# A change to a kernel

A Trainium2 kernel in raw Bass. Each change is traced through the code before it is run; then its result is given, and at the end why.

## The inputs

From the reference program:

~~~python
D_MODEL = 1024
BATCH = 1
SEQ = 256
DEPTH = 2
HEAD_DIM = 64
N_DIFF_HEADS = 4
DIFF_V_DIM = 2 * HEAD_DIM
DIFF_QK = N_DIFF_HEADS * 2 * HEAD_DIM
DIFF_WIDTH = N_DIFF_HEADS * DIFF_V_DIM
N_FOX_HEADS = 8
FOX_WIDTH = N_FOX_HEADS * HEAD_DIM
N_BUCKETS = 32
MAX_DISTANCE = 128
Q_BLOCK = 128
N_KEYS = 128
N_EXPERTS = N_KEYS * N_KEYS
PEER_HEADS = 8
PEER_TOPK = 16
PEER_QDIM = 256
PEER_HALF = PEER_QDIM // 2
TOKEN_BLOCK = 128
EPS = 1e-6
IN_SIZES = (DIFF_QK, DIFF_QK, DIFF_WIDTH, FOX_WIDTH, FOX_WIDTH, FOX_WIDTH, N_FOX_HEADS, D_MODEL, D_MODEL)
IN_WIDTH = sum(IN_SIZES)
CTX_LEN = 256
GRID_W = 64
N_MOD = 9
D_FF = 2816
FNET_GROUPS = 4
FNET_GROUP_DIM = 128
FNET_DIM = FNET_GROUPS * FNET_GROUP_DIM
NA_HEADS = 8
NA_HEAD_DIM = 64
NA_DIM = NA_HEADS * NA_HEAD_DIM
NA_KH = 8
NA_KW = 16
AB_IN_DIM = FNET_DIM + 3 * NA_DIM
AB_OUT_DIM = FNET_DIM + NA_DIM
MLA_HEADS = 8
MLA_NOPE = 128
MLA_ROPE = 64
MLA_V = 128
MLA_Q_RANK = 384
MLA_KV_RANK = 128
ROPE_BASE = 10000.0
def setup_inputs(seed=0):
    out = dict(first_inputs(seed))
    for name, value in second_inputs(seed + 1).items():
        if name != "x":
            out[name + "_2"] = value
    return out
def setup_inputs(seed=0):
    import zlib
    import numpy as np
    out = dict(_drawn_inputs(seed))
    spreads = {}
    factors = {'b_forget': 2.676,
     'diff_subln_g': 4.432,
     'norm2_g': 6.366,
     'final_norm_g': 2.815,
     'norm_g_2': 8.0,
     'ab_rpb_2': 8.0,
     'mla_g_q_2': 8.0,
     'mla_g_kv_2': 26.296,
     'final_g_2': 7.883}
    for name, (base, spread) in spreads.items():
        noise = np.random.default_rng([zlib.crc32(name.encode()), seed]).standard_normal(out[name].shape)
        drawn = base * np.exp(spread * noise) if base else spread * noise
        out[name] = __import__('jax').numpy.asarray(drawn.astype(out[name].dtype))
    for name, factor in factors.items():
        out[name] = (out[name] * factor).astype(out[name].dtype)
    return out
~~~

## The kernel

This version passes the check below. Parts that the changes do not touch are left out, as marked.

~~~python
import math
from contextlib import ExitStack
import numpy as np
import concourse.bass as bass
from concourse import mybir
F32 = mybir.dt.float32
F32R = mybir.dt.float32r
U32 = mybir.dt.uint32
ALU = mybir.AluOpType
ACT = mybir.ActivationFunctionType
AX = mybir.AxisListType.X
P = 128
D = 1024
KD = D // P
S = 256
NB = S // P
# ... lines 17 to 19 left out
NH = 8
# ... lines 21 to 45 left out
for _L in range(DEPTH):
    PLAN += [(f"{n}{_L}", f"{n}{_L}", c, False) for n, c in (
        ("vv", 8), ("dq", 4), ("dk", 4), ("fq", 4), ("fk", 4), ("gt", 16), ("mo", 8), ("ou", 8), ("wq", 16))]
# ... lines 49 to 103 left out
    for L in range(DEPTH):
        last = [-1] * (PR + 2)
# ... lines 106 to 115 left out
    Q, s = p // 4, p % 4
    if Q == QUADS // 2:
        return False
    if Q == QUADS - 1:
        return s % 2 == 0
    if L == 0:
        return s != 1 if Q < QUADS // 2 and Q % 2 == 0 else s % 2 == 0
    return s % 2 == 0 if Q < QUADS // 2 or Q % 2 == 0 else s == 2
def pe_sums(L, p):
    return sum(on_pe(0, i) for i in range(PAIRS * L)) + sum(on_pe(L, i) for i in range(p))
def dve_sums(L, p):
    return PAIRS * L + p - pe_sums(L, p)
def route_at(b, h):
    return PH * b + h
def scored_at(b, h):
    return 2 * b + h if h < EARLY_HEADS else 2 * h + b
def program(nc, io, place):
    with ExitStack() as ctx:
        sem = lambda name: ctx.enter_context(nc.semaphore(name))
        def sb(stack, name, shape, dt=F32):
            return stack.enter_context(nc.sbuf_tensor(name, shape, dt))
        bank = [ctx.enter_context(nc.psum_tensor(f"bank{i}", [P, 512], F32)) for i in range(8)]
        first, raw_before, split_before, order = {}, {}, {}, []
        n_raw = n_split = 0
        for name, src, n, split in PLAN:
            first[name], raw_before[name], split_before[name] = len(order), n_raw, n_split
            for t in range(n):
# ... lines 143 to 148 stand in the diff
        unit_done = sem("unit_done")
        n_sq, n_tok, n_tr, n_eva, n_evd, t_ready = (sem(n) for n in (
            "norm_squares", "norm_scaled", "norm_transposed", "norm_evac_low", "norm_evac_high", "t_ready"))
        pj_ev, v_eva, v_evd = sem("proj_evac"), sem("v_evac_act"), sem("v_evac_dve")
        ff_mm, fg_d, fg_a, cum_mm, cT_ev = (sem(n) for n in (
            "forget_mm", "forget_dve", "forget_act", "cumsum_mm", "cumsum_evac"))
        lam_d, lam_a = sem("lambda_dve"), sem("lambda_act")
        ada_full = [sem(f"ada_full{i}") for i in range(4)]
        silu_done, ada_used, mod_d = sem("cond_silu"), sem("ada_used"), sem("mods_dve")
        a_lg, a_mt, a_ex, a_rc, a_wt, a_tr, a_cp, a_pv, a_out = (sem(n) for n in (
            "att_logits", "att_max", "att_exp", "att_recip", "att_weights", "att_transposed", "att_copied",
            "att_values", "att_out"))
        ds_sq, ds_r, ds_n, ds_tr, dT_ev = (sem(n) for n in (
            "subln_squares", "subln_rstd", "subln_scaled", "subln_transposed", "subln_evac"))
        sig_done, mg_d, ou_first, xo = sem("gate_sigmoid"), sem("merge_dve"), sem("out_first_block"), sem("x_after_attention")
        c_rows = sem("forget_rows")
        vv_first, wq_half, wq_half_ev = sem("v_first_block"), sem("query_first_block"), sem("query_first_block_evac")
        wq_ev, sc_mm, sc_ev = sem("query_evac"), sem("scores_mm"), sem("scores_evac")
        rt, rt_fin, rt_exp, idx_ready = sem("route_dve"), sem("route_gates"), sem("route_exp"), sem("idx_ready")
        pair_full = [sem(f"pair_full{i}") for i in range(PR + 2)]
        dots_done, gelu_done, w_done, dg_done, vp_done, vd_done, xg = (sem(n) for n in (
            "dots_done", "gelu_done", "weights_done", "diag_done", "sums_pe", "sums_dve", "x_after_peer"))
        c_sq, c_st, c_rs, c_ap, c_hd = (sem(n) for n in (
            "ctx_squares", "ctx_stat", "ctx_rstd", "ctx_applied", "ctx_h"))
        c_sg, c_gt, c_f, c_res = (sem(n) for n in ("ctx_sigmoid", "ctx_gated", "ctx_f", "ctx_residual"))
        ab_ev, ab_v, ab_f1, ab_f1c, ab_f2, ab_y = (sem(n) for n in (
            "ab_evac", "ab_v_evac", "fft_channels", "fft_channels_evac", "fft_tokens", "fft_evac"))
        kv_ev, kv_d = sem("ctx_kv_evac"), sem("ctx_kv_normed")
        warm_src = sem("idle_matmul_source")
# ... lines 178 to 184 left out
        hT = sb(ctx, "hT", [P, KD, S])
# ... lines 186 to 194 left out
        qkT = sb(block1, "qkT", [P, 24, S])
        xc = sb(block1, "xc", [P, KD, S])
        x = sb(block1, "x", [P, NB, D])
        one = {n: sb(block1, n + "_sb", list(io[n].shape)) for n in (
            "norm1_g", "norm2_g", "final_norm_g", "subln_g", "lam", "keysT", "iota16")}
        biases = sb(block1, "biases", [P, 2 * D])
        one["relb"] = biases[:, 0:4 * S].rearrange("p (h t) -> p h t", t=S)
        one["causal"] = biases[:, 4 * S:5 * S]
        one["tri"] = biases[:, 5 * S:7 * S].rearrange("p (b t) -> p b t", t=S)
        one["w_ff"] = biases[:, 1792:1920].rearrange("p (l k h) -> p l k h", l=DEPTH, k=KD)
        fg = biases[:, 1920:1984].rearrange("p (a t) -> p a t", a=4)
        one["b_forget"] = biases[:, 1984:2000].rearrange("p (l h) -> p l h", l=DEPTH)
# ... lines 207 to 238 left out
        sc0 = qkT[:, 16:24, :].rearrange("p h (two n) -> p h two n", two=2)
# ... lines 240 to 242 left out
        cT = oneh[0:NH, :, :, :].rearrange("p a b c -> p (a b c)")[:, 0:S]
        f_c = qkT
        x_warm, tdft_tile = qkT[:, 23, :], keep["tdft"][:, 0, 0, :]
# ... lines 246 to 256 left out
        def mm_unit(pe, name, t, out, act_T):
            w = slot(pe, name, t)
            for k in range(KD):
                last = pe.matmul(out, w[:, k * P:(k + 1) * P], act_T[:, k, :], start=(k == 0), stop=(k == KD - 1))
            last.then_inc(unit_done, 1)
# ... lines 262 to 268 left out
        def att_copy(act, J, nt, tb0):
# ... lines 270 to 272 left out
            act.activation(pt[:, J % 2, 0:nt * P], bank[tb0 + J % 2][:, 0:nt * P], ACT.Copy).then_inc(a_cp, 1)
# ... lines 274 to 295 left out
                src = pr[:, J % 2, cols] if biased else bank[lb + J % 2][:, cols]
                last = act.activation(pr[:, J % 2, cols], src, ACT.Exp, bias=stat[:, J % 2, m:m + 1],
                                      scale=-1.0 if biased else 1.0, accum_out=stat[:, J % 2, 4 + m:5 + m])
            last.then_inc(a_ex, 1)
        def att_weights(dve, J, g, nk, mix=None):
            dve.wait_ge(a_ex, J + 1)
            rc = stat[:, J % 2, 8:8 + g]
            dve.reciprocal(rc, stat[:, J % 2, 4:4 + g]).then_inc(a_rc, 1)
            dve.wait_ge(a_rc, 2 * J + 1)
            p0 = pr[:, J % 2, 0:nk]
            p1 = pr[:, J % 2, nk:2 * nk] if g == 2 else None
            if mix is not None:
                dve.tensor_scalar(p1, p1, rc[:, 1:2], mix, ALU.mult, ALU.mult).then_inc(a_rc, 1)
                dve.wait_ge(a_rc, 2 * J + 2)
                dve.scalar_tensor_tensor(out=p0, in0=p0, scalar=rc[:, 0:1], in1=p1, op0=ALU.mult,
                                         op1=ALU.add).then_inc(a_wt, 1)
            elif g == 2:
                dve.tensor_scalar(p0, p0, rc[:, 0:1], None, ALU.mult).then_inc(a_rc, 1)
                dve.tensor_scalar(p1, p1, rc[:, 1:2], None, ALU.mult).then_inc(a_wt, 1)
            else:
                dve.sem_inc(a_rc, 1)
                dve.tensor_scalar(p0, p0, rc[:, 0:1], None, ALU.mult).then_inc(a_wt, 1)
        def sync(sp):
            for b in range(NB):
                sp.dma_start(x[:, b, :], io["x"][:, b, :]).then_inc(x_in[b], 16)
            for u, (row, split, value) in enumerate(order):
# ... lines 322 to 328 stand in the diff
                if u >= RING:
# ... lines 330 to 336 stand in the diff
            if i == PR:
                return att[:, :, :, :].rearrange("p a b c -> p (a b c)")
            return biases[:, :] if L else ctxKV[:, :]
        def spare_read(eng, i):
            p = last_in(0, i)
            if on_pe(0, p):
                eng.wait_ge(vp_done, pe_sums(0, p) + 1)
            else:
                eng.wait_ge(vd_done, dve_sums(0, p) + 1)
        def gpsimd(pool):
            for L in range(DEPTH):
                if L:
                    pool.wait_ge(xg, 4 * L)
                else:
                    for b in range(NB):
                        pool.wait_ge(x_in[b], 16)
                for i, (layer, t, _) in enumerate(ADA[L]):
                    u = ADA_AT[L] + i
                    if i >= 4:
                        pool.wait_ge(ada_used, ada_products(u - 3))
                    pool.dma_start(ada_w[u % 4], io["ada"][layer * NMOD * KD + t]).then_inc(ada_full[u % 4], 16)
                for p in range(PAIRS):
                    N, b = PAIRS * L + p, p // SLOTS
                    if p % TOPK == 0:
                        pool.wait_ge(idx_ready, 16 * L + p // TOPK + 1)
                    place_, _, before = PLACES[N]
                    if before < 0 and place_ >= PR - 1:
                        pool.wait_ge(unit_done, used(f"ou{L}", 7))
                    if before >= 0:
                        if on_pe(L, before):
                            pool.wait_ge(vp_done, pe_sums(L, before) + 1)
                        else:
                            pool.wait_ge(vd_done, dve_sums(L, before) + 1)
                    pool.indirect_dma_start(
                        out=pair_at(L, place_), out_offset=None, in_=io[f"expert_uv{L}"],
                        in_offset=bass.IndirectOffsetOnAxis(ap=idx[:, b, p % SLOTS:p % SLOTS + 1], axis=0)
                    ).then_inc(pair_full[place_], 16)
            late_loads(pool)
        def pair_rows(eng, L, p, v):
            place_, turn, _ = PLACES[PAIRS * L + p]
            eng.wait_ge(pair_full[place_], 16 * turn)
            return pair_at(L, place_)[:, v * D:(v + 1) * D]
        def pe_transposes(pe, z, b):
            if z % 2:
                pe.wait_ge(xo, 4 * (z // 2) + 2 * b + 2)
            else:
                pe.wait_ge(n_tok, z + b + 1)
            src = x[:, b, :] if z % 2 else n_place(z, b)
            for c in range(2):
                for k in range(4):
                    last = pe.transpose(bank[n_bank(z, b) + c][:, k * P:(k + 1) * P],
                                        src[:, (c * 4 + k) * P:(c * 4 + k + 1) * P], ident[:])
                last.then_inc(n_tr, 1)
# ... lines 390 to 403 stand in the diff
            return 2 * hp if m else 20 + hp
        def pe_filler(pe, L, f):
            name, t = (f"fq{L}", f) if f < 4 else (f"fk{L}", f - 4) if f < 8 else (f"gt{L}", f - 8)
            if f >= 2:
                pe.wait_ge(pj_ev, 32 * L + 8 + f - 1)
            if f == 3:
                pe.wait_ge(cT_ev, L + 1)
            mm_unit(pe, name, t, bank[6 + f % 2][:, 0:S], hT)
        def pe_logits1(pe, L, n):
            J = JOBS1[L] + n
            b = n // 4 % 2
            nk = (b + 1) * P
            if J >= 2:
                pe.wait_ge(a_ex, J - 1)
            if n < 8:
                hh = n % 4
                if n == 0:
                    pe.wait_ge(pj_ev, 32 * L + 8)
                    pe.wait_ge(fg_d, 6 * L + 2)
                for m in range(2):
                    last = pe.matmul(bank[J % 2][:, m * nk:(m + 1) * nk], qkT[:, 2 * hh + m, b * P:(b + 1) * P],
                                     qkT[:, 16 + hh, 0:nk], start=True, stop=True)
            else:
                hp = n % 4
                pe.wait_ge(pj_ev, 32 * L + 12 + hp + 1)
                pe.wait_ge(c_rows, 64 * (L + 1))
                for m in range(2):
                    last = pe.matmul(bank[J % 2][:, m * nk:(m + 1) * nk], qkT[:, 8 + 2 * hp + m, b * P:(b + 1) * P],
                                     qkT[:, fox_k(hp, m), 0:nk], start=True, stop=True)
# ... lines 433 to 461 left out
        def pe_scores(pe, L, h, b):
# ... lines 463 to 468 left out
            for c in range(2):
                last = pe.matmul(score_bank(b, h)[:, c * P:(c + 1) * P], qkT[:, 2 * h + c, b * P:(b + 1) * P],
                                 one["keysT"][:, L, c, :], start=True, stop=True)
            last.then_inc(sc_mm, 1)
        def pe_out(pe, L, b, ks):
            for k in ks:
# ... lines 475 to 480 left out
                if b:
                    last.then_inc(unit_done, 1)
            if b == 0:
                last.then_inc(ou_first, 1)
        def pe_query_half(pe, L, t, b):
# ... lines 486 to 496 left out
            for k in range(KD):
                last = pe.matmul(bank[4 + t % 2][:, b * P:(b + 1) * P], w[:, k * P:(k + 1) * P], hT[:, k, b * P:(b + 1) * P],
                                 start=(k == 0), stop=(k == KD - 1))
            last.then_inc(unit_done if b else wq_half, 1)
# ... lines 501 to 517 left out
        def pe_ffn_ctx(pe, F, n_in, n_out):
            for j in range(UPS):
# ... lines 520 to 524 left out
                if j < 44:
                    mm_unit(pe, f"cup{F}", j, bank[2 + 2 * (m % 3) + j % 2][:, 0:S], hT)
                yield
            res = (0, 2, 3)[F]
            for j in range(TAIL):
                if j < 22:
# ... lines 531 to 539 left out
                    last.then_inc(unit_done, 1)
# ... lines 541 to 549 left out
        def pe_ab(pe):
            u, q, y = f_c[:, 0:4, :], f_c[:, 4:12, :], f_c[:, 12:20, :]
            for j in range(AB_STEPS):
                if j < 12:
# ... lines 554 to 557 left out
                    mm_unit(pe, "cabi", j, bank[4 + j % 2][:, 0:S], hT)
# ... lines 559 to 572 left out
                if 0 <= i < 4:
# ... lines 574 to 576 left out
                    for kk in range(2):
                        for b in range(NB):
                            last = pe.matmul(bank[6 + b][:, :], hT[:, 2 * i + kk, b * P:(b + 1) * P],
                                             w[:, kk * 512:(kk + 1) * 512], start=(i == 0 and kk == 0), stop=(i == 3 and kk == 1))
                    last.then_inc(unit_done, 1)
# ... lines 582 to 605 left out
                if 0 <= st < 8:
# ... lines 607 to 610 left out
                    mm_unit(pe, "cabo", st, bank[4 + st % 2][:, 0:S], y)
# ... lines 612 to 623 left out
        def pe_ctx_kv(pe):
            pe.wait_ge(c_hd, 40)
            for t in range(2):
                mm_unit(pe, "ckv", t, bank[4 + t][:, 0:S], hT)
                yield
            pe.wait_ge(kv_ev, 3)
            pe.matmul(bank[6][:, 0:S], ones[:, 2, :], gs[:, 2, :], start=True, stop=True).then_inc(c_st, 1)
            yield
        def pe_ctx(pe, L):
            if L == 0:
                yield from pe_first_norm(pe, 0)
                yield from pe_ffn_ctx(pe, 0, 0, 1)
                yield from pe_ab(pe)
            else:
                yield from pe_first_norm(pe, 2)
                yield from pe_ffn_ctx(pe, 1, 2, 3)
                yield from pe_ffn_ctx(pe, 2, 3, 4)
                yield from pe_ctx_kv(pe)
        def pe_idle(pe, src, n):
            for _ in range(n):
                pe.matmul(bank[7][:, 0:S], src[:, 0:P], src, start=True, stop=True)
        def tensor(pe):
            pe.wait_ge(warm_src, 1)
            pe_idle(pe, x_warm, 16)
            pe.wait_ge(early_in, 48)
            for L in range(DEPTH):
                z = 2 * L
                if L == 0:
                    pe_transposes(pe, 0, 0)
                    pe_normed(pe, 0, 0)
                pe_v(pe, L, 0, range(V_EARLY if L else 0, KD))
                pe_transposes(pe, z, 1)
# ... lines 656 to 671 stand in the diff
                for n in range(17):
                    if n < 16:
                        if n != 8:
                            pe_logits1(pe, L, n)
                        for _ in range(1 if n < 8 or n >= 14 else 2):
                            pe_filler(pe, L, f)
                            f += 1
                        if n == 8:
                            pe_logits1(pe, L, n)
                    else:
                        pe_filler(pe, L, f)
                    if n == 2:
                        pe.wait_ge(fg_d, 6 * L + 6)
                        pe.wait_ge(pj_ev, 32 * L + 8 + f - 1)
                        for b in range(NB):
                            last = pe.matmul(bank[6 + f % 2][0:NH, S:2 * S], fg[:, 3, b * NH:(b + 1) * NH], one["tri"][:, b, :],
                                             start=(b == 0), stop=(b == NB - 1))
                        last.then_inc(cum_mm, 1)
                    if n >= 1:
                        att_weights_pe(pe, JOBS1[L] + n - 1, tiles1(n - 1), 2)
                    if n >= 2:
                        pe_values1(pe, L, n - 2)
                pe_filler(pe, L, 23)
                for b in range(NB):
                    pe.wait_ge(ds_n, 2 * L + b + 1)
                    pe.wait_ge(pj_ev, 32 * L + 31 + b)
# ... lines 698 to 703 left out
                for st in range(KD):
# ... lines 705 to 711 left out
                    last.then_inc(unit_done, 1)
# ... lines 713 to 726 left out
                for h in range(PH):
                    for t in (2 * h, 2 * h + 1):
                        if t < 2 * EARLY_HEADS:
                            pe_query_half(pe, L, t, 1)
                        else:
                            pe.wait_ge(wq_ev, 16 * L + t - 1)
                            mm_unit(pe, f"wq{L}", t, bank[4 + t % 2][:, 0:S], hT)
# ... lines 734 to 773 left out
        def act_norm_evac(act, z, gain, blocks=range(NB), halves=1):
            for b in blocks:
                for c in range(halves):
                    act.wait_ge(n_tr, 4 * z + 2 * b + c + 1)
                    for k in range(4 * c, 4 * c + 4):
                        last = act.activation(hT[:, k, b * P:(b + 1) * P], bank[n_bank(z, b) + c][:, k % 4 * P:(k % 4 + 1) * P],
                                              ACT.Copy, scale=gain[:, k:k + 1])
                    last.then_inc(n_evd if c else n_eva, 1)
        def act_two_heads(act, dst, bk):
            for m in range(2):
                last = act.activation(dst[:, m, :], bk, ACT.Copy, scale=half[:, m:m + 1])
            return last
        def act_filler(act, L, f):
            bk = bank[6 + f % 2][:, 0:S]
            if f < 4:
                act.wait_ge(unit_done, used(f"fq{L}", f))
                for m in range(2):
                    last = act.activation(qkT[:, 8 + 2 * f + m, :], bk, ACT.Identity, bias=half[:, 3 + m:4 + m],
                                          scale=half[:, m:m + 1])
                last.then_inc(pj_ev, 1)
            elif f < 8:
                act.wait_ge(unit_done, used(f"fk{L}", f - 4))
                for m in range(2):
                    last = act.activation(qkT[:, fox_k(f - 4, m), :], bk, ACT.Identity, bias=half[:, 7 + m:8 + m],
                                          scale=half[:, 5 + m:6 + m])
                last.then_inc(pj_ev, 1)
            else:
                act.wait_ge(unit_done, used(f"gt{L}", f - 8))
                act.activation(gateT[:, f - 8, :], bk, ACT.Copy).then_inc(pj_ev, 1)
# ... lines 803 to 807 left out
        def act_pair(act, L, p):
# ... lines 809 to 815 left out
            act.activation(wts[:, one_], gel[:, one_], ACT.Copy, scale=gates[:, b, p % SLOTS:p % SLOTS + 1]).then_inc(w_done, 1)
            if on_pe(L, p):
# ... lines 818 to 821 left out
                act.activation(dg[:, k % AHEAD, :], ident[:], ACT.Copy, scale=wts[:, one_]).then_inc(dg_done, 1)
# ... lines 823 to 835 left out
        def act_h_ctx(act, n, k):
            L, j = ((0, 0), (0, 1), (0, 2), (1, 0), (1, 1))[n]
            act.wait_ge(c_ap, 8 * n + k + 1)
            act.activation(hT[:, k, :], hT[:, k, :], ACT.Identity, bias=mods[:, L, 3 * j * KD + k, CTX:CTX + 1]
# ... lines 840 to 856 left out
        def act_ffn_ctx(act, F, n_out):
            for j in range(UPS):
                if j % 2 == 0 and j:
                    m = j // 2 - 1
                    act.wait_ge(unit_done, used(f"cup{F}", 2 * m))
# ... lines 862 to 877 left out
        def act_ab_evac(act, t, bk, u, q, kT):
            if t < 4:
                last = act.activation(u[:, t, :], bk, ACT.Copy)
            elif t < 8:
                last = act_two_heads(act, q[:, 2 * (t - 4):2 * (t - 4) + 2, :], bk)
            else:
                last = act.activation(kT[:, t - 8, :], bk, ACT.Copy)
            last.then_inc(ab_ev, 1)
        def act_fft_channels(act, s, g):
# ... lines 887 to 891 left out
            act.activation(pr[:, g % 2, :], bank[g % 2 + (0 if s else 2)][:, :], ACT.Copy).then_inc(ab_f1c, 1)
        def act_ab(act):
            u, q, y = f_c[:, 0:4, :], f_c[:, 4:12, :], f_c[:, 12:20, :]
            for j in range(AB_STEPS):
                t = j - 1
                if 0 <= t < 12:
                    act.wait_ge(unit_done, used("cabi", t))
# ... lines 899 to 904 left out
                if 0 <= g < 4:
                    act.wait_ge(ab_f2, g + 1)
                    act.activation(y[:, g, :], bank[6 + g % 2][:, 0:S], ACT.Copy).then_inc(ab_y, 1)
                if j == 16:
                    act.wait_ge(unit_done, used("cabv", 3))
                    for b in range(NB):
                        act.activation(ctxV[:, b, :], bank[6 + b][:, :], ACT.Copy).then_inc(ab_v, 1)
                for n in ab_jobs(j, 6):
                    J = JOBS_CTX + n
                    act.wait_ge(a_pv, J + 1)
                    act.activation(y[:, 4 + n % 4, n // 4 * P:(n // 4 + 1) * P], bank[4 + J % 2][:, 0:P], ACT.Copy
# ... lines 916 to 923 left out
        def act_ctx_kv(act):
            yield
            act.wait_ge(unit_done, used("ckv", 0))
            act.activation(ckr[:, 0, S:2 * S], bank[4][:, 0:S], ACT.Copy).then_inc(kv_ev, 1)
            yield
            act.wait_ge(unit_done, used("ckv", 1))
            act.activation(ckr[:, 1, S:2 * S], bank[5][:, 0:S], ACT.Copy).then_inc(kv_ev, 1)
# ... lines 931 to 945 left out
        def act_condition_in(act):
            for i in range(2):
                act.dma_start(cond[i], io["cond"][i]).then_inc(cond_in, 16)
        def act_condition(act, L):
            act.wait_ge(cond_in, 32 * (L + 1))
            for i in range(2):
                act.activation(cond[i], cond[i], ACT.Silu).then_inc(silu_done, 1)
        def scalar(act):
            for L in range(DEPTH):
                z = 2 * L
                if L == 0:
                    act.dma_start(keep["half"][:], io["half"]).then_inc(early_in, 16)
                    act.dma_start(keep["ident"][:], io["ident"]).then_inc(early_in, 16)
                    act.dma_start(one["norm1_g"][:], io["norm1_g"]).then_inc(early_in, 16)
                    act.wait_ge(early_in, 48)
                    act.activation(stat[:, 0, 12:13], half[:, 2:3], ACT.Sqrt)
                    act_norm_squares(act, z)
                    act_condition_in(act)
                else:
                    act_norm_squares(act, z, [1])
                act_norm_evac(act, z, one["norm1_g"][:, L], range(min(L, 1), NB))
                if L == 0:
                    act_condition(act, 0)
                for b in range(NB):
                    act.wait_ge(*((unit_done, used(f"vv{L}", 7)) if b else (vv_first, L + 1)))
                    act.activation(v_tok[:, b, 512:1024], bank[4 + 2 * b + 1][:, :], ACT.Copy).then_inc(v_eva, 1)
# ... lines 972 to 980 stand in the diff
                act.activation(fg[:, 2, :], fg[:, 1, :], ACT.Exp).then_inc(fg_a, 1)
                f = 0
                for n in range(17):
                    if n < 16:
                        nk = (n // 4 % 2 + 1) * P
                        if n != 8:
                            att_exp(act, JOBS1[L] + n, 2, nk, True)
                        for _ in range(1 if n < 8 or n >= 14 else 2):
                            act_filler(act, L, f)
                            f += 1
                        if n == 8:
                            att_exp(act, JOBS1[L] + n, 2, nk, True)
                        if n == 3:
                            act.wait_ge(cT_ev, L + 1)
                            act.wait_ge(pj_ev, 32 * L + 12)
                            for m in range(2):
                                act.dma_start(qkT[CROW[m]:CROW[m] + 1, 8 + m:16:2, :], cT[m:NH:2, :]).then_inc(c_rows, 16)
                        if n == 7:
                            act.wait_ge(pj_ev, 32 * L + 16)
                            for m in range(2):
                                act.dma_start(qkT[CROW[m] + 1:CROW[m] + 2, fox_k(0, m):fox_k(0, m) + (7 if m else 4):1 + m, :],
                                              cT[m:NH:2, :]).then_inc(c_rows, 16)
                    else:
                        act_filler(act, L, f)
                    if n == 0:
                        act.wait_ge(fg_d, 6 * L + 5)
                        act.activation(fg[:, 1, :], fg[:, 2, :], ACT.Ln).then_inc(fg_a, 1)
                    if n == 2:
                        act.wait_ge(cum_mm, L + 1)
                        act.activation(cT[:, :], bank[6 + f % 2][0:NH, S:2 * S], ACT.Copy).then_inc(cT_ev, 1)
# ... lines 1011 to 1016 left out
                for b in range(NB):
                    act.wait_ge(ds_tr, 2 * L + b + 1)
                    act.activation(dT[:, :, b * P:(b + 1) * P], bank[6 + b][:, :].rearrange("p (h t) -> p h t", h=ND),
                                   ACT.Copy, scale=lamb[:, 6:7]).then_inc(dT_ev, 1)
                act.wait_ge(pj_ev, 32 * L + 32)
# ... lines 1022 to 1025 left out
                act.wait_ge(unit_done, used(f"mo{L}", 7))
                act.dma_start(g2row, io["norm2_rows"][L]).then_inc(row_in, 16)
                act.activation(stat[:, 0, 12:13], half[:, 2:3], ACT.Sqrt)
                act_norm_evac(act, z + 1, one["norm2_g"][:, L], [0])
                act_norm_squares(act, z + 1, [0])
                for t in range(2 * EARLY_HEADS):
# ... lines 1032 to 1035 left out
                    act.activation(qkT[:, t, 0:P], bank[4 + t % 2][:, 0:P], ACT.Copy).then_inc(wq_half_ev, 1)
                    if t == 2:
                        act_norm_evac(act, z + 1, one["norm2_g"][:, L], [1])
                    if t % 2:
                        act_scores(act, L, t // 2, 0)
                for h in range(PH):
                    for t in (2 * h, 2 * h + 1):
                        act.wait_ge(unit_done, used(f"wq{L}", t))
                        cols = slice(P if t < 2 * EARLY_HEADS else 0, S)
                        act.activation(qkT[:, t, cols], bank[4 + t % 2][:, cols], ACT.Copy).then_inc(wq_ev, 1)
# ... lines 1046 to 1080 left out
            act_norm_evac(act, 2 * DEPTH, one["final_norm_g"][:, :], [1])
            act_second(act)
        def act_scores(act, L, h, b):
# ... lines 1084 to 1088 left out
            act.activation((sc0, sc1)[b][:, h, :, :], score_bank(b, h)[:, 0:S].rearrange("p (c n) -> p c n", c=2), ACT.Copy,
# ... lines 1090 to 1096 left out
        def next_gain(L):
            return one["norm1_g"][:, L + 1] if L + 1 < DEPTH else one["final_norm_g"][:, :]
        def dve_norm_evac(dve, z, gain, blocks=range(NB)):
            for b in blocks:
                dve.wait_ge(n_tr, 4 * z + 2 * b + 2)
                dve.tensor_tensor(hT[:, 4:8, b * P:(b + 1) * P], bank[n_bank(z, b) + 1][:, :].rearrange("p (k t) -> p k t", k=4),
# ... lines 1103 to 1203 left out
        def dve_route_third(dve, L, b, h):
# ... lines 1205 to 1212 left out
            dve.tensor_tensor(oneh[:], bf2[:].unsqueeze(3).to_broadcast(full),
                              one["iota16"][:, :].unsqueeze(1).unsqueeze(1).to_broadcast(full), ALU.is_equal).then_inc(rt, 1)
# ... lines 1215 to 1281 left out
        def dve_apply_ctx(dve, n, ks):
            L, j = ((0, 0), (0, 1), (0, 2), (1, 0), (1, 1))[n]
            for k in ks:
                dve.scalar_tensor_tensor(out=hT[:, k, :], in0=xc[:, k, :], scalar=gA[:, L, j, k, CTX:CTX + 1], in1=rs[:, 0, :],
# ... lines 1286 to 1290 left out
        def dve_residual_ctx(dve, R, m):
            L, j, name, t = ((0, 0, "cdn0", last_unit(m)), (0, 1, "cabo", m), (0, 2, "cdn1", last_unit(m)),
                             (1, 0, "cdn2", last_unit(m)))[R]
            dve.wait_ge(unit_done, used(name, t))
# ... lines 1295 to 1306 left out
        def dve_ffn_ctx(dve, F, n_out):
            R = (0, 2, 3)[F]
            for j in range(UPS + TAIL):
                if j % 2 == 0 and 4 <= j <= 46:
# ... lines 1311 to 1314 left out
                    dve.wait_ge(unit_done, used(f"cup{F}", 2 * m + 1))
# ... lines 1316 to 1349 left out
            else:
                yield from dve_first_norm(dve, 2)
                yield from dve_ffn_ctx(dve, 1, 3)
                yield from dve_ffn_ctx(dve, 2, 4)
                yield from dve_ctx_kv(dve)
        def vector(dve):
            dve.memset(x_warm, 0.0).then_inc(warm_src, 1)
            for L in range(DEPTH):
                z = 2 * L
                dve_at[0] = 0
                dve_norm_scale(dve, z, range(min(L, 1), NB))
                if L == 0:
                    dve.wait_ge(early_in, 48)
                dve_norm_evac(dve, z, one["norm1_g"][:, L], range(min(L, 1), NB))
                dve.wait_ge(silu_done, 2 * (L + 1))
                for b in range(NB):
                    dve_ada(dve, L, 5 + 2 * L)
                    dve.wait_ge(*((unit_done, used(f"vv{L}", 7)) if b else (vv_first, L + 1)))
                    dve.tensor_copy(v_tok[:, b, 0:512], bank[4 + 2 * b][:, :]).then_inc(v_evd, 1)
                dve_ada(dve, L, 5)
                dve.wait_ge(const_in, CONSTS)
                lm = one["lam"]
                for i in range(2):
                    dve.tensor_tensor(lprod[:, i, :], lm[:, L, 2 * i, :], lm[:, L, 2 * i + 1, :], ALU.mult).then_inc(lam_d, 1)
                dve.wait_ge(lam_d, 6 * L + 2)
                dve.tensor_reduce(lamb[:, 0:2], lprod, AX, ALU.add).then_inc(lam_d, 1)
# ... lines 1376 to 1382 stand in the diff
                dve.wait_ge(fg_d, 6 * L + 3)
                dve.tensor_tensor(az, az, z_, ALU.min).then_inc(fg_d, 1)
                dve.wait_ge(lam_a, L + 1)
                dve.tensor_tensor(lamb[:, 4:5], lamb[:, 3:4], lamb[:, 2:3], ALU.subtract).then_inc(lam_d, 1)
                dve.wait_ge(lam_d, 6 * L + 4)
                dve.tensor_scalar(lamb[:, 5:6], lamb[:, 4:5], -lam_init(L), None, ALU.add).then_inc(lam_d, 1)
                dve.tensor_scalar(lamb[:, 6:7], one["subln_g"][:, L:L + 1], 1.0 - lam_init(L), None, ALU.mult).then_inc(lam_d, 1)
                dve.wait_ge(lam_d, 6 * L + 6)
                for n in range(18):
                    if n < 16:
                        nk = (n // 4 % 2 + 1) * P
                        if n < 8:
                            att_biased_max(dve, JOBS1[L] + n, 2, nk, one["relb"][:, n % 4, S - nk:S])
                        else:
                            att_biased_max(dve, JOBS1[L] + n, 2, nk, one["causal"][:, S - nk:S])
                        if n == 0:
                            dve.wait_ge(fg_a, 2 * L + 1)
                            dve.tensor_scalar(ez, ez, 1.0, None, ALU.add).then_inc(fg_d, 1)
                        if n == 1:
                            dve.wait_ge(fg_a, 2 * L + 2)
                            dve.scalar_tensor_tensor(out=ls, in0=z_, scalar=0.0, in1=az, op0=ALU.min,
                                                     op1=ALU.subtract).then_inc(fg_d, 1)
                        dve_ada(dve, L, 1)
                        att_weights(dve, JOBS1[L] + n, 2, nk, lamb[:, 5:6] if n < 8 else None)
                    if n >= 2:
                        dve_out1(dve, L, n - 2)
# ... lines 1409 to 1414 left out
                for st in range(KD):
                    bk, other = bank[st % 4], pt[:, st % 2, 0:S]
                    dve.wait_ge(unit_done, used(f"mo{L}", st))
# ... lines 1418 to 1426 left out
                for b in range(NB):
                    if b:
                        dve.wait_ge(unit_done, used(f"ou{L}", 7))
# ... lines 1430 to 1434 left out
                    dve_norm_evac(dve, z + 1, one["norm2_g"][:, L], [b])
# ... lines 1436 to 1461 left out
            dve_norm_evac(dve, 2 * DEPTH, one["final_norm_g"][:, :], [1])
# ... lines 1463 to 1484 left out
        def store(sp):
            for i in (0, 2):
                sp.wait_ge(l_a, i + 1)
                sp.dma_start(io["out"][:, 2 * i:2 * i + 2, :], h2[:, 2 * i:2 * i + 2, :]).then_inc(stored, 16)
            sp.wait_ge(stored, 16 * 4)
# ... lines 1490 to 1507 left out
        def act_lat_square(act, n, k):
# ... lines 1509 to 1512 left out
            act.activation(sqb[:, k % 4, :], hT[:, k, :], ACT.Square).then_inc(l_sq, 1)
        def act_lat_high(act, n, k):
            L, j = NORMS[n]
            if k == 0:
                act.wait_ge(mod_d, 4 if n >= 4 else 3 if n >= 1 else 2)
                act.activation(high[n][:, :, S:SX], mods[:, L, 3 * j * KD:(3 * j + 1) * KD, LAT:LAT + 1].to_broadcast([P, KD, 2]),
                               ACT.Copy).then_inc(l_sh, 1)
            if n:
                act.wait_ge(l_res, 8 * (n - 1) + k + 1)
            act.activation(high[n][:, k, 0:S], hT[:, k, :], ACT.Copy, scale=gA[:, L, j, k, LAT:LAT + 1]).then_inc(l_h, 1)
        def dve_lat_low(dve, n, k):
# ... lines 1524 to 1532 left out
            dve.scalar_tensor_tensor(out=low[n][:, k, 0:S], in0=hT[:, k, :], scalar=gA[:, L, j, k, LAT:LAT + 1],
# ... lines 1534 to 1543 left out
        def dve_residual(dve, R, m):
# ... lines 1545 to 1550 left out
            dve.scalar_tensor_tensor(out=hT[:, m, :], in0=src[:, 0:S],
                                     scalar=mods[:, L, (3 * j + 2) * KD + m, LAT:LAT + 1], in1=hT[:, m, :], op0=ALU.mult,
                                     op1=ALU.add).then_inc(l_res, 1)
        def act_high(act, s):
# ... lines 1555 to 1558 left out
            act.activation(wr[:, s % SPLIT, :], ring[:, u % RING, :], ACT.Copy).then_inc(w_high, 1)
# ... lines 1560 to 1614 left out
        def act_ffn(act, F):
            n, s0 = FFN_NORM[F], S0[F]
            def f_high(m):
                act.wait_ge(l_f, KF * F + m + 1)
                act.activation(fr[:, m, :], ft[:, m % 2, :], ACT.Copy).then_inc(l_fr, 1)
# ... lines 1620 to 1633 left out
            for d in range(23):
                if d == 2:
                    act.activation(stat[:, 0, 12:13], half[:, 2:3], ACT.Sqrt)
                for m in range(KD):
                    if last_unit(m) + 1 == d:
# ... lines 1639 to 1641 left out
                        if F == 3:
                            act.activation(h2[:, m, :], hT[:, m, :], ACT.Copy, scale=late["final_g"][:, m:m + 1]).then_inc(l_fin, 1)
# ... lines 1644 to 1773 left out
        def act_lat_ab(act):
            act_lat_root(act, 1)
            for t in range(16):
# ... lines 1777 to 1779 left out
                if 4 <= t < 8:
# ... lines 1781 to 1783 left out
                    last = act_two_heads(act, lab_q[:, 2 * (t - 4):2 * (t - 4) + 2, :], whole)
# ... lines 1785 to 1788 left out
            for b in range(NB):
                act.wait_ge(ab_vt, b + 1)
                act.activation(lab_v[:, b, :], bank[4 + b][:, :], ACT.Copy).then_inc(ab_v, 1)
            for n in range(18):
# ... lines 1793 to 1796 left out
                if n >= 3 and n % 2:
# ... lines 1798 to 1800 left out
                    act.activation(hr1[:, i % 4, toks], bank[4 + i % 2][:, 0:P], ACT.Copy).then_inc(a_or, 1)
            for g in range(6):
                if g < 4:
                    act_fft_channels(act, 1, g)
                if g >= 2:
                    act.wait_ge(ab_f2, 4 + g - 1)
                    act.activation(yr[:, g - 2, 0:S], bank[6 + g % 2][:, 0:S], ACT.Copy).then_inc(ab_y, 1)
# ... lines 1808 to 1868 left out
        def pe_mla(pe):
# ... lines 1870 to 1893 left out
            for h in range(NH):
# ... lines 1895 to 1897 left out
                last.then_inc(unit_done if h == NH - 1 else m_mm, 1)
# ... lines 1899 to 1906 left out
            for n in range(16 + 3):
                if n < 16:
                    J, hh, b = JOBS_MLA + n, n // 2, n % 2
                    pe.wait_ge(a_ex, J - 1)
                    pe.wait_ge(m_kv, NH)
# ... lines 1912 to 1915 left out
                    if b == 0 and hh + 2 < NH:
# ... lines 1917 to 1922 left out
                if 0 <= n - 2 < 16:
                    J = JOBS_MLA + n - 2
                    if n == 2:
                        pe.wait_ge(m_kv, NH + 1)
# ... lines 1927 to 1934 left out
                if n >= 4 and n % 2 == 0:
# ... lines 1936 to 1941 left out
                    last.then_inc(unit_done if h == NH - 1 else m_mm, 1)
# ... lines 1943 to 1951 left out
        def act_mla(act):
            act_lat_root(act, 4)
            for t in range(5):
# ... lines 1955 to 1965 left out
                if t < 3:
                    act.wait_ge(m_ev, t + 1)
                    act.activation(cqr[:, t, :], cq[:, t, :], ACT.Copy, scale=late["mla_gq"][:, t:t + 1]).then_inc(m_cr, 1)
# ... lines 1969 to 1973 left out
            for h in range(NH):
                act.wait_ge(*((unit_done, used("mkv", 0)) if h == NH - 1 else (m_mm, h + 1)))
                act.activation(qa[:, h, :], bank[h % 4][:, 0:S], ACT.Copy).then_inc(m_kv, 1)
            act.wait_ge(m_mm, NH)
            act.activation(ctok[:, :, :].rearrange("p a r -> p (a r)"), bank[5][:, :], ACT.Copy).then_inc(m_kv, 1)
            for n in range(20):
# ... lines 1980 to 1983 left out
                if 2 <= n < 18:
                    J, hh, b = JOBS_MLA + n - 2, (n - 2) // 2, n % 2
                    act.wait_ge(a_pv, J + 1)
                    if hh >= 2:
                        act.wait_ge(m_mm, NH + hh - 1)
                    act.activation(ov[:, hh % 2, b * P:(b + 1) * P], bank[4 + J % 2][:, 0:P], ACT.Copy).then_inc(a_out, 1)
                if n >= 5 and n % 2:
                    h = (n - 5) // 2
                    act.wait_ge(*((unit_done, used("mkv", 1)) if h == NH - 1 else (m_mm, NH + h + 1)))
                    act.activation(hr1[:, h, 0:S], bank[7][:, 0:S], ACT.Copy).then_inc(a_or, 1)
# ... lines 1994 to 2007 left out
        def dve_mla(dve):
# ... lines 2009 to 2048 left out
            for n in range(20):
                if n < 16:
                    att_plain_max(dve, JOBS_MLA + n, 1, 2 * S)
                    if n % 2 == 0 and n // 2 + 2 < NH:
# ... lines 2053 to 2079 left out
        def act_second(act):
            act.wait_ge(n_evd, 10)
            act.wait_ge(n_eva, 10)
            act.activation(rsx[:, S:SX], keep["cdft"][:, 0:1].to_broadcast([P, 2]), ACT.Copy)
# ... lines 2084 to 2114 left out
        lat_cond_in, lat_ada_used = sem("lat_cond_in"), sem("lat_ada_used")
        lat_ada_full = [sem(f"lat_ada_full{i}") for i in range(3)]
        mod_step = sem("mods_step")
        n_root, n_rstd, ds_root, c_root, l_root, m_root = (sem(n) for n in (
            "norm_root", "norm_rstd", "subln_root", "ctx_root", "lat_root", "mla_root"))
        sp_used, w_high, w_low = sem("split_unit_done"), sem("weights_high"), sem("weights_low")
        l_sq, l_st, l_rs, l_a, l_h, l_l, l_res = (sem(n) for n in (
            "lat_squares", "lat_stat", "lat_rstd", "lat_out", "lat_high", "lat_low", "lat_residual"))
        l_sh, l_shl, l_tg, l_tu, ab_t, ab_qt, ab_vt, m_t = (sem(n) for n in (
            "shift_high", "shift_low", "lat_gate_scaled", "lat_up_scaled", "ab_scaled", "ab_q_shifted", "ab_v_transposed",
            "mla_scaled"))
        l_si, l_f, l_fr, l_fl = (sem(n) for n in ("lat_silu", "lat_f", "lat_f_high", "lat_f_low"))
        m_ev, m_st, m_rs, m_ap, m_q, m_rot, m_r1, m_rp, m_mm, m_kv = (sem(n) for n in (
            "mla_evac", "mla_stat", "mla_rstd", "mla_applied", "mla_q", "mla_rotated", "mla_rope_parts",
            "mla_roped", "mla_kv_mm", "mla_kv"))
        stored, l_fin = sem("stored"), sem("lat_weighted")
        m_lo = sem("mla_out_low")
        a_or, ab_yl, m_cr, m_cl = (sem(n) for n in ("att_out_high", "fft_low", "mla_cq_high", "mla_cq_low"))
# ... lines 2133 to 2157 left out
        with ExitStack() as for_mla:
            qT = sb(for_mla, "qT", [P, 8, 2 * S])
            qa = sb(for_mla, "qa", [P, NH, S])
# ... lines 2161 to 2172 left out
        def _(sp):
            sync(sp)
            store(sp)
# ... lines 2176 to 2197 left out
def _layout(v):
    f = np.float32
    parts = {}
    for L in range(DEPTH):
        w = v["w_in"][L]
        dq, dk, dv, fq, fk, fv = (w[:, i * 512:(i + 1) * 512] for i in range(6))
        for name, a in (("dq", dq), ("dk", dk), ("fq", fq), ("fk", fk), ("gt", w[:, 3080:]), ("wq", v["w_query"][L])):
# ... lines 2205 to 2223 left out
    uk = v["mla_w_uk_2"][0].reshape(P, NH, P).transpose(2, 1, 0).reshape(P, NH * P)
# ... lines 2225 to 2231 left out
    io = {"stream": np.concatenate(list(parts.values()), 0)}
# ... lines 2233 to 2246 left out
        io[n] = _cols(v[n])
# ... lines 2248 to 2250 left out
    io["b_forget"] = np.repeat(v["b_forget"][None], P, 0)
    tri = (np.arange(S)[:, None] <= np.arange(S)[None]).astype(f)
    io["tri"] = tri.reshape(NB, P, S).transpose(1, 0, 2)
    io["w_ff"] = v["w_in"][:, :, 3072:3080].reshape(DEPTH, KD, P, NH).transpose(2, 0, 1, 3)
    io["keysT"] = v["sub_keys"].transpose(3, 0, 1, 2)
    io["iota16"] = np.repeat(np.arange(TOPK, dtype=f)[None], P, 0)
    for L in range(DEPTH):
# ... lines 2258 to 2270 left out
    rp = np.where(inside[None, None, :, None, :], rp, f(NEG)).reshape(NH, NB, P, S)
    rp = rp.transpose(2, 1, 0, 3).reshape(P, NB * NH, S)
# ... lines 2273 to 2296 left out
def kernel(**inputs):
# ... lines 2298 to 2301 left out
    io = {n: nc.dram_tensor("in_" + n, a.shape, F32, kind="ExternalInput").ap() for n, a in arrays.items()}
    io["out"] = nc.dram_tensor("out_0", (P, KD, S), F32, kind="ExternalOutput").ap()
# ... lines 2304 to 2307 left out
~~~

## The check

Each version is built for the chip and then run in the instruction-level simulator with its race detector on. The run must end, and the outputs must be finite and agree with the reference within bounds. A version can fail by a data race, a semaphore race, a deadlock, NaN or inf, wrong values, a read of memory that it has not written, or a refusal by the build. The simulator fills memory that was never written with NaN and refuses most reads of bytes that still belong to an earlier tile. The race detector takes semaphore waits and drains, with what follows from them, as order. Queue order serves between TensorE's matmuls and transposes, except in the row-tile case below; on another engine it does not order a compute instruction's write after an earlier compute instruction's read, whatever the distance. It also counts as data races, when nothing orders them, two engines on one PSUM bank and 32-partition quadrant, reads included; two matmuls from different row tiles of one tiling mode into one bank and quadrant; and two Pool instructions in which different Q7 cores both read or both write the same 16 partitions, the cores being counted from each operand's start partition. A wait on an engine's compute instruction covers its earlier compute instructions. Most reads of SBUF or PSUM bytes last written under another tensor's name are refused, padding included.

## Change 1, to the kernel above

~~~diff
--- before.py
+++ after.py
@@ -143,6 +143,7 @@
                 n_raw, n_split = n_raw + (not split), n_split + split
                 order.append((place[src] + t, split, n_split if split else n_raw))
         x_in = [sem(f"x_in{b}") for b in range(NB)]
+        forget_in = sem("forget_weights_in")
         early_in, const_in, row_in, cond_in, late_in, bias_in = (
             sem(n) for n in ("early_in", "const_in", "norm2_row_in", "cond_in", "late_in", "bias_in"))
         slot_full = [sem(f"slot_full{i}") for i in range(RING)]
@@ -322,7 +323,7 @@
                 if u == RING:
                     for name in ("relb", "lam", "w_ff", "b_forget", "tri", "causal", "subln_g", "norm2_g",
                                  "final_norm_g", "keysT", "iota16"):
-                        sp.dma_start(one[name][:], io[name]).then_inc(const_in, 16)
+                        sp.dma_start(one[name][:], io[name]).then_inc(forget_in if name == "w_ff" else const_in, 16)
                     for name in ("ada_b", "norm_g", "ones", "cdft", "tdft", "mla_gkv"):
                         sp.dma_start(keep[name][:], io[name]).then_inc(const_in, 16)
                     sp.dma_start(xc[:], io["ctxT"]).then_inc(const_in, 16)
@@ -330,7 +331,7 @@
                     _, old_split, old_value = order[u - RING]
                     sp.wait_ge(w_low if old_split else unit_done, old_value)
                 sp.dma_start(ring[:, u % RING, :], io["stream"][row]).then_inc(slot_full[u % RING], 16)
-        CONSTS = 16 * 18
+        CONSTS = 16 * 17
         def pair_at(L, i):
             if i < PR:
                 return gring[:, i, :]
@@ -390,14 +391,23 @@
         def pe_normed(pe, z, b):
             pe.wait_ge(n_eva, 2 * z + b + 1)
             pe.wait_ge(n_evd, 2 * z + b + 1)
+        def pe_forget(pe, L, b, k):
+            if k == 0:
+                pe.wait_ge(forget_in, 16)
+            last = pe.matmul(bank[b][:, S:S + NH], hT[:, k, b * P:(b + 1) * P], one["w_ff"][:, L, k, :],
+                             start=(k == 0), stop=(k == KD - 1))
+            if b == 0 and k == KD - 1:
+                last.then_inc(ff_mm, 1)
         def pe_v(pe, L, b, ks):
             for k in ks:
                 w = slot(pe, f"vv{L}", k)
                 for c in range(2):
                     last = pe.matmul(bank[4 + 2 * b + c][:, :], hT[:, k, b * P:(b + 1) * P], w[:, c * 512:(c + 1) * 512],
                                      start=(k == 0), stop=(k == KD - 1))
-                if b:
-                    last.then_inc(unit_done, 1)
+                    if b and c:
+                        last.then_inc(unit_done, 1)
+                    if b:
+                        pe_forget(pe, L, 1 - c, k)
             if b == 0 and KD - 1 in ks:
                 last.then_inc(vv_first, 1)
         def fox_k(hp, m):
@@ -656,16 +666,10 @@
                 pe_normed(pe, z, 1)
                 pe_v(pe, L, 1, range(KD))
                 for t in range(8):
-                    if t >= 4:
-                        pe.wait_ge(pj_ev, 32 * L + t - 3)
-                    mm_unit(pe, f"dq{L}" if t < 4 else f"dk{L}", t % 4, bank[t % 4][:, 0:S], hT)
+                    if t >= 2:
+                        pe.wait_ge(pj_ev, 32 * L + t - 1)
+                    mm_unit(pe, f"dq{L}" if t < 4 else f"dk{L}", t % 4, bank[2 + t % 2][:, 0:S], hT)
                 pe.wait_ge(const_in, CONSTS)
-                pe.wait_ge(pj_ev, 32 * L + 7)
-                for b in range(NB):
-                    for k in range(KD):
-                        last = pe.matmul(bank[b][:, 0:NH], hT[:, k, b * P:(b + 1) * P], one["w_ff"][:, L, k, :],
-                                         start=(k == 0), stop=(k == KD - 1))
-                last.then_inc(ff_mm, 1)
                 pe.wait_ge(v_eva, 2 * L + 2)
                 pe.wait_ge(v_evd, 2 * L + 2)
                 f = 0
@@ -972,9 +976,9 @@
                 for t in range(8):
                     act.wait_ge(unit_done, used(f"dq{L}", t) if t < 4 else used(f"dk{L}", t - 4))
                     if t < 4:
-                        act_two_heads(act, qkT[:, 2 * t:2 * t + 2, :], bank[t][:, 0:S]).then_inc(pj_ev, 1)
+                        act_two_heads(act, qkT[:, 2 * t:2 * t + 2, :], bank[2 + t % 2][:, 0:S]).then_inc(pj_ev, 1)
                     else:
-                        act.activation(qkT[:, 16 + t - 4, :], bank[t - 4][:, 0:S], ACT.Copy).then_inc(pj_ev, 1)
+                        act.activation(qkT[:, 16 + t - 4, :], bank[2 + t % 2][:, 0:S], ACT.Copy).then_inc(pj_ev, 1)
                 act.wait_ge(lam_d, 6 * L + 3)
                 act.activation(lamb[:, 2:4], lamb[:, 0:2], ACT.Exp).then_inc(lam_a, 1)
                 act.wait_ge(fg_d, 6 * L + 4)
@@ -1376,7 +1380,7 @@
                 dve.wait_ge(ff_mm, L + 1)
                 z_, az, ez, ls = (fg[:, i, :] for i in range(4))
                 for b in range(NB):
-                    dve.tensor_tensor(z_[:, b * NH:(b + 1) * NH], bank[b][:, 0:NH], one["b_forget"][:, L, :],
+                    dve.tensor_tensor(z_[:, b * NH:(b + 1) * NH], bank[b][:, S:S + NH], one["b_forget"][:, L, :],
                                       ALU.add).then_inc(fg_d, 1)
                 dve.wait_ge(fg_d, 6 * L + 2)
                 dve.tensor_scalar(az, z_, -1.0, None, ALU.mult).then_inc(fg_d, 1)
~~~

### Trace

1. The diff, hunk by hunk.
- Hunk 1 adds one semaphore, `forget_in`.
- Hunk 2 makes the `w_ff` load count on `forget_in` and not on `const_in`.
- Hunk 3 lowers `CONSTS` from 16*18 to 16*17.
- Hunk 4 adds `pe_forget`, which writes `bank[b][:, S:S + NH]` from `hT` and `w_ff`. `pe_v` calls it for b=1, and the `unit_done` increment moves inside the c loop.
- Hunk 5 moves the dq/dk products to banks 2 and 3 with `t >= 2` waits on `pj_ev`. It removes the old forget block together with its wait `pj_ev >= 32L+7`.
- Hunk 6 makes ACT evacuate from `bank[2 + t % 2]`.
- Hunk 7 makes DVE read the forget sums at columns 256 to 263 of banks 0 and 1.

2. Semaphore budget and counts. The printed `sem(...)` calls other than the two sized by RING and PR come to about 140; the core has 256, of which some are reserved. For `const_in`, the first tuple has 11 names, less `w_ff` gives 10; the second has 6; `xc` adds 1. That is 17, as the new constant says (the old sum was 18). The printed waits on `const_in` use `CONSTS`, the full total, so no partial set of DMAs can meet them. `forget_in` receives exactly one 16, and its wait is 16. That also holds at L=1, since nothing clears it.

3. Does any reader of `w_ff` still rely on `const_in`? The only printed reader is the forget product, now guarded by `if k == 0: pe.wait_ge(forget_in, 16)`. In `pe_v` the order at k=0 is c=0, v matmul, then `pe_forget(…, 1, 0)`, whose wait precedes its matmul. Every later forget matmul follows in the PE stream. DVE reads `b_forget`, still on `const_in`, after `dve.wait_ge(const_in, CONSTS)`.

4. Can the new early wait deadlock? PE now waits for `w_ff` before it releases the first vv slot. SP issues units 0 to RING-1 with no slot wait. At u == RING it issues the constants first, and only afterwards meets `if u >= RING:` and `sp.wait_ge(... unit_done, old_value)`. Block 0 and block 1 both read vv slots 0 to 7 and only block 1 releases them, so the ring already holds 8 or more. SP therefore issues `w_ff` with no dependence on PE, and the wait resolves.

5. Increments in `pe_v`. For b=1, k=0: c=0 writes bank 6, forget block 1 writes bank 1, c=1 writes bank 7 and carries `unit_done`, forget block 0 writes bank 0. At k=7 the same happens and the last matmul carries `ff_mm`. That is 8 `unit_done` increments, as before, so all `used(...)` values stand. The slot's last reader is the c=1 matmul, since forget does not read `w`. The release covers the c=0 read because matmuls complete in program order. For b=0 no forget runs and `vv_first` still rides on the last v matmul.

6. Does `ff_mm` cover both blocks? Its carrier is b=0, k=7, which comes after b=1, k=7. A wait on it covers bank 1 as well. There is one increment per L and DVE waits `L + 1`. This closes.

7. Accumulation groups. Four groups are open at once: banks 6, 7, 1 and 0. The Trainium skill's PSUM page says `first_mm` clears bits across the whole 2 KiB bank on the quadrants written, so sharing a bank would be the danger. Each of the four has its own bank, with one start at k=0 and a stop at k=7. The dq products, which previously started in banks 0 and 1, would collide there with the unread forget sums; they now use banks 2 and 3. Nothing printed starts a group in bank 0 or 1 between forget and DVE's read.

8. Who used banks 0 and 1 before forget writes them? The body of `n_bank` is left out. The old code wrote bank 0 with dq t=0 and bank 1 with t=1 directly after `pe_v(pe, L, 1, ...)`, whose only waits were the slot fills. The new writes come after the same `pe_normed(pe, z, 1)`, which waits `n_eva` and `n_evd` to `2z+2`. Could a slot fill have ordered an engine read of these banks? Slot fills follow from SP waits on `unit_done` or `w_low`; those on `unit_done` are PE releases of earlier units, and in this stretch they add no ACT or DVE progress on banks 0 and 1. The norm evacuations for block 0 are earlier counts of the same two semaphores. ACT and DVE meanwhile evacuate v block 0 from banks 5 and 4. No collision follows from the printed lines.

9. v block 1 evacuation against forget. After `unit_done` of vv 7, ACT reads bank 7 and DVE reads bank 6, while PE may still run forget block 0 in bank 0. The banks differ.

10. dq/dk by hand at L=0. t=0 writes bank 2 and t=1 bank 3, no wait. Any transposes of block 1 there were evacuated by step 8's waits. t=2 waits `pj_ev >= 1`, the evacuation of t=0 from bank 2. t=3 waits 2. t=4 waits 3, which is bank 2's t=2. t=7 waits 6, which is t=5 from bank 3. ACT increments once per t in order and reads `bank[2 + t % 2]` in both branches, so they match. At L=1, t=2 waits 33, and L=0 ends at 32 by the final printed wait `pj_ev, 32 * L + 32`. ACT needs only `unit_done` per t, so no cycle forms.

11. The removed wait `32L+7` had protected banks 0 to 3 against undrained dk outputs. Banks 2 and 3 next have users after `pe_logits1` n=0, which waits `pj_ev >= 32L+8`, so t=6 and t=7 are out.

12. DVE's forget read against the logits. `pe_logits1` n=0 also waits `fg_d >= 6L+2`, and the two DVE `tensor_tensor` reads make exactly these two increments. Fillers before n=1 use banks 6 and 7. So neither bank 0 nor bank 1 is rewritten before both reads. Concurrent ACT evacuation is in banks 2 and 3.

13. DVE now may write `z_` earlier. At L=1 the older reader of `z_` is DVE's `ls` operation at L=0, increment `fg_d` 6. PE waited for 6, then did `cum_mm` and the attention work DVE later waited for, so it is ordered. ACT's reads of `fg` planes 1 and 2 at L=0 precede its `cT` evacuation and later attention results in the same way. `lprod` and `lamb` are untouched.

14. Operands. The matmul has an `hT` [128,128] stationary slice and a `w_ff` [128,8] moving slice, fp32 as before, with output at columns 256 to 263 of 512. `hT` block 0 was normalised before `pe_v` block 0, block 1 by `pe_normed(pe, z, 1)`. The next `hT` writer is the second norm, after the attention output, and fillers read `hT` later still. `w_ff` lives in `biases`, overwritten by L=1 gathers only after `unit_done, used("ou1", 7)`; that PE completion covers all the forget reads.

15. Weighing. The riskiest new access is the forget sums sitting in banks 0 and 1 through the dq/dk phase. It is closed by moving dq/dk to `bank[2 + t % 2]` and by `pe.wait_ge(fg_d, 6 * L + 2)`. The early constant wait is closed by SP issuing constants ahead of its slot wait. What remains is only the unprinted `n_bank` and the unprinted waits on constants. The forecast is a pass.

Verdict before the run: it passes the check (chance of passing: 92 in 100).

### Result

The version passed the check.

## Why change 1 passed

A near version failed with a data race:

~~~text
PsumBankConflict: PSUM bank conflict (core 0): DVE READ(bank0) and the earlier PE WRITE(bank0) both use PSUM bank 0, partitions 0-31, and nothing orders them: the earlier instruction is PE instruction #120 and engine DVE is only synchronized with PE instructions through #80.
Prior Instruction I-1579 :  PE Matmult out=[dt.float32@bank0_set:[[512, 128], [1, 256]]] in=[dt.float32@hT_set+1792:[[2048, 128], [1, 256]], dt.float32@ring_set+3968:[[9216, 128], [1, 128]]] start_tensor_calc=False stop_tensor_calc=True tile_size=(128, 128) tile_position=(0, 0)  update:S[unit_done]++1
[cut]
~~~

From that version to this one:

~~~diff
--- before.py
+++ after.py
@@ -667,7 +667,7 @@
                 pe_v(pe, L, 1, range(KD))
                 for t in range(8):
-                    if t >= 4:
-                        pe.wait_ge(pj_ev, 32 * L + t - 3)
-                    mm_unit(pe, f"dq{L}" if t < 4 else f"dk{L}", t % 4, bank[t % 4][:, 0:S], hT)
+                    if t >= 2:
+                        pe.wait_ge(pj_ev, 32 * L + t - 1)
+                    mm_unit(pe, f"dq{L}" if t < 4 else f"dk{L}", t % 4, bank[2 + t % 2][:, 0:S], hT)
                 pe.wait_ge(const_in, CONSTS)
                 pe.wait_ge(v_eva, 2 * L + 2)
@@ -977,7 +977,7 @@
                     act.wait_ge(unit_done, used(f"dq{L}", t) if t < 4 else used(f"dk{L}", t - 4))
                     if t < 4:
-                        act_two_heads(act, qkT[:, 2 * t:2 * t + 2, :], bank[t][:, 0:S]).then_inc(pj_ev, 1)
+                        act_two_heads(act, qkT[:, 2 * t:2 * t + 2, :], bank[2 + t % 2][:, 0:S]).then_inc(pj_ev, 1)
                     else:
-                        act.activation(qkT[:, 16 + t - 4, :], bank[t - 4][:, 0:S], ACT.Copy).then_inc(pj_ev, 1)
+                        act.activation(qkT[:, 16 + t - 4, :], bank[2 + t % 2][:, 0:S], ACT.Copy).then_inc(pj_ev, 1)
                 act.wait_ge(lam_d, 6 * L + 3)
                 act.activation(lamb[:, 2:4], lamb[:, 0:2], ACT.Exp).then_inc(lam_a, 1)
~~~

The forget sums are now made during `pe_v` and stay in banks 0 and 1, columns 256 to 263, until DVE adds `b_forget`. DVE waits for `ff_mm`, then for nothing later on PE. The easiest break is therefore a later PE write into either bank before those two reads. `bank[2 + t % 2][:, 0:S]` keeps all eight dq/dk outputs in banks 2 and 3, and `pe.wait_ge(fg_d, 6 * L + 2)` holds the first logits, which do use banks 0 and 1, until both reads are done.

The near version kept `bank[t % 4]`. Its message names DVE's read of bank 0 against PE #120, whose output is columns 0 to 255 and which carries `unit_done`. DVE was ordered only through #80. If #80 is the `ff_mm` matmul, 40 matmuls later is the end of the fifth unit, dk t=0 (likely). The columns are disjoint, but the stated check counts any two engines on one bank and quadrant. The Trainium skill's PSUM page says likewise that disjoint columns still collide.

Sharing two banks needs the new `pj_ev` waits: t=2 waits for 1 and t=7 for 6, each the evacuation of that bank's previous product. `w_ff` has its own `forget_in`, and 10 + 6 + 1 = 17 loads remain on `const_in`.

On a chip. No chip run of this version is shown, and a pass in the simulator leaves that open.

The trace in hindsight. The forecast was right. Steps 10 and 12 decided it, with step 7 naming the dq/dk move. Step 11 is false: "had protected banks 0 to 3". Seven evacuations cover t=0 to 6; t=7 in bank 3 is the eighth, and the forget block wrote only banks 0 and 1. Step 12 is false in "Fillers before n=1 use banks 6 and 7": only f=0 runs, in bank 6. Step 8, and step 10's remark on transposes, rested on the unprinted `n_bank`; step 11 rested on left-out attention code for the next users of banks 2 and 3. The pass settles these for the simulator.

To carry over. When a PSUM result is produced earlier and read by another engine later, list every PE write to that bank up to the wait on the read, including writes to other columns. Then recheck the reuse waits of whatever was moved to fewer banks.
